# A change to a kernel

A Trainium2 kernel in Tile for eight cores. Each change is traced through the code before it is run; then its result is given, and at the end why.

## The inputs

From the reference program:

~~~python
D_MODEL = 1024
BATCH = 1
SEQ = 512
DEPTH = 1
CHUNK = 64
EPS = 1e-6
LRU_WIDTH = D_MODEL
LRU_HEADS = 8
LRU_HEAD_DIM = LRU_WIDTH // LRU_HEADS
LRU_CONV = 4
LRU_C = 8.0
CONV_WIDTH = D_MODEL
CONV_GROUPS = 8
CONV_K = 3
N_BRANCHES = 2
IN_COLS = 2 * LRU_WIDTH + 3 * CONV_WIDTH + N_BRANCHES * D_MODEL
PEER_HEADS = 8
PEER_NKEYS = 128
PEER_N = PEER_NKEYS * PEER_NKEYS
PEER_DKEY = 256
PEER_HALF = PEER_DKEY // 2
PEER_TOPK = 16
PEER_BLOCK = 128
kernel_name = "hybrid_rglru_shortconv_peer"
_drawn_inputs = setup_float32
def setup_float32(seed: int = 0) -> dict:
    key = jax.random.key(0)
    ks = jax.random.split(key, 20)
    f = jnp.float32
    L = DEPTH
    def nrm(k, shape, scale):
        return jax.random.normal(k, shape, f) * scale
    x = nrm(ks[0], (BATCH, SEQ, D_MODEL), 1.0)
    norm1_g = 1.0 + nrm(ks[1], (L, D_MODEL), 0.02)
    w_in = nrm(ks[2], (L, D_MODEL, IN_COLS), D_MODEL ** -0.5)
    conv_a_w = nrm(ks[3], (L, LRU_CONV, LRU_WIDTH), LRU_CONV ** -0.5)
    conv_a_b = nrm(ks[4], (L, LRU_WIDTH), 0.01)
    w_a = nrm(ks[5], (L, LRU_HEADS, LRU_HEAD_DIM, LRU_HEAD_DIM), LRU_HEAD_DIM ** -0.5)
    b_a = nrm(ks[6], (L, LRU_WIDTH), 0.01)
    w_x = nrm(ks[7], (L, LRU_HEADS, LRU_HEAD_DIM, LRU_HEAD_DIM), LRU_HEAD_DIM ** -0.5)
    b_x = nrm(ks[8], (L, LRU_WIDTH), 0.01)
    a_init = jax.random.uniform(ks[9], (L, LRU_WIDTH), f, 0.9, 0.999)
    sig = a_init ** (1.0 / LRU_C)
    lru_lambda = jnp.log(sig) - jnp.log1p(-sig)
    conv_b_w = nrm(ks[10], (L, CONV_K, CONV_WIDTH), CONV_K ** -0.5)
    w_out = nrm(ks[11], (L, D_MODEL, D_MODEL), D_MODEL ** -0.5)
    norm2_g = 1.0 + nrm(ks[12], (L, D_MODEL), 0.02)
    peer_wq = nrm(ks[13], (L, D_MODEL, PEER_HEADS * PEER_DKEY), D_MODEL ** -0.5)
    peer_subkeys = nrm(ks[14], (L, PEER_HEADS, 2, PEER_NKEYS, PEER_HALF), PEER_HALF ** -0.5)
    peer_u = nrm(ks[15], (L, PEER_N, D_MODEL), D_MODEL ** -0.5)
    peer_v = nrm(ks[16], (L, PEER_N, D_MODEL), PEER_HEADS ** -0.5)
    final_g = 1.0 + nrm(ks[17], (D_MODEL,), 0.02)
    return {"x": x, "norm1_g": norm1_g, "w_in": w_in, "conv_a_w": conv_a_w, "conv_a_b": conv_a_b,
            "w_a": w_a, "b_a": b_a, "w_x": w_x, "b_x": b_x, "lru_lambda": lru_lambda,
            "conv_b_w": conv_b_w, "w_out": w_out, "norm2_g": norm2_g, "peer_wq": peer_wq,
            "peer_subkeys": peer_subkeys, "peer_u": peer_u, "peer_v": peer_v, "final_g": final_g}
def setup_float32(seed=0):
    import zlib
    import numpy as np
    out = dict(_drawn_inputs(seed))
    spreads = {}
    factors = {'b_a': 51.297, 'b_x': 38.198, 'final_g': 8.238}
    for name, (base, spread) in spreads.items():
        noise = np.random.default_rng([zlib.crc32(name.encode()), seed]).standard_normal(out[name].shape)
        drawn = base * np.exp(spread * noise) if base else spread * noise
        out[name] = __import__('jax').numpy.asarray(drawn.astype(out[name].dtype))
    for name, factor in factors.items():
        out[name] = (out[name] * factor).astype(out[name].dtype)
    return out
def setup_inputs():
    return {k: jnp.asarray(v).astype(jnp.bfloat16) for k, v in setup_float32(0).items()}
~~~

## The kernel

This version passes the check below.

~~~python
from concourse import mybir
import concourse.bass as bass
from concourse.masks import make_identity
BF = mybir.dt.bfloat16
F32 = mybir.dt.float32
U32 = mybir.dt.uint32
A = mybir.AluOpType
AF = mybir.ActivationFunctionType
AX = mybir.AxisListType
GROUPS = [list(range(8))]
EPS = 1e-6
def input_shard_spec():
    a = ("core_a", "core_b", "hbm")
    return {
        "conv_a_w": (None, None, a),
        "conv_a_b": (None, a),
        "w_a": (None, a, None, None),
        "b_a": (None, a),
        "w_x": (None, a, None, None),
        "b_x": (None, a),
        "lru_lambda": (None, a),
        "conv_b_w": (None, None, a),
        "peer_wq": (None, None, a),
        "peer_subkeys": (None, a, None, None, None),
        "peer_u": (None, a, None),
        "peer_v": (None, a, None),
    }
def kernel(tc, ins, outs):
    nc = tc.nc
    pid = nc.sync.partition_id()
    out = outs[0][0]
    E = mybir.EngineType
    with tc.sbuf_pool(name="sb", bufs=1) as sb, tc.psum_pool(name="ps", bufs=1) as ps:
        mgr = [sb.tile([128, 8, 32], BF, name=f"mgr{h}") for h in range(2)]
        xall = [sb.tile([128, 8, 8, 32], BF, name=f"xall{h}") for h in range(2)]
        pk = [sb.tile([128, 96], BF, name=f"pk{h}") for h in range(2)]
        gt = [sb.tile([128, 8, 256], BF, name=f"gt{m}") for m in range(4)]
        orx = [sb.tile([64, 8, 256], BF, name=f"orx{m}") for m in range(3)]
        orl = [sb.tile([128, n], BF, name=f"orl{d}") for d, n in enumerate((512, 384, 128))]
        fin = [sb.tile([128, 1024], BF, name=f"fin{m}") for m in range(3)]
        fil = [sb.tile([128, 512], BF, name=f"fil{d}") for d in range(2)]
        shared = [t[:] for t in mgr + xall + pk + gt + orx + orl + fin + fil]
        with tc.collective(replica_groups=GROUPS, shared_outs=shared, sems=21) as cc:
            sems = list(cc.sems)
            def send(dst, src, **how):
                sem = sems.pop(0)
                inc = cc.remote_dma_broadcast_einops(dst, src, remote_sem=sem, **how)
                cc.wait_inc(sem, inc, acquire=[dst])
            K = dict(tc=tc, nc=nc, ins=ins, out=out, sb=sb, ps=ps, pid=pid, send=send, mgr=mgr,
                     xall=xall, pk=pk, gt=gt, orx=orx, orl=orl, fin=fin, fil=fil)
            with tc.manual_schedule(engines={E.PE, E.DVE, E.Activation, E.SP, E.Pool}):
                with tc.sbuf_pool(name="arena", bufs=1) as arena:
                    body(arena=arena, **K)
def rstd(nc, r, ms, nhalf, eps=EPS):
    nc.gpsimd.tensor_scalar(out=r, in0=ms, scalar1=eps, scalar2=None, op0=A.add)
    nc.gpsimd.tensor_tensor(out=r, in0=r, in1=nhalf[0 : r.shape[0], 0:1], op=A.pow)
class At:
    def __init__(self, arena, offset):
        self.arena, self.offset = arena, offset
    def tile(self, shape, dtype, name, bufs=1):
        n = {BF: 2, F32: 4, U32: 4}[dtype]
        for s in shape[1:]:
            n *= s
        n = (n + 31) // 32 * 32
        if not hasattr(self, "seen"):
            self.seen = {}
        if name not in self.seen:
            self.seen[name] = self.offset
            self.offset += n * bufs
        return self.arena.tile(shape, dtype, name=name, bufs=bufs, offset=self.seen[name])
def body(*, tc, nc, ins, out, sb, arena, ps, pid, send, mgr, xall, pk, gt, orx, orl, fin, fil):
    V, S, T, P = nc.vector, nc.scalar, nc.tensor, nc.gpsimd
    ld = nc.sync.dma_start
    a_x, a_w, a_v, ea = At(arena, 0), At(arena, 16384), At(arena, 30720), At(arena, 63488)
    def mm_tile(name="mm", bufs=4):
        return ps.tile([128, 512], F32, name=name, bufs=bufs)
    def tp_tile():
        return ps.tile([128, 8, 128], BF, name="tp", bufs=2)
    lam = ea.tile([1, 128], BF, name="lam")
    nc.scalar.dma_start(out=lam[:], in_=ins["lru_lambda"][:, :])
    a_g = At(arena, 47104)
    g1 = a_g.tile([128, 1024], BF, name="g1")
    nc.scalar.dma_start(out=g1[:], in_=ins["norm1_g"][0:1, :].broadcast_to([128, 1024]))
    rows = ea.tile([10, 128], BF, name="rows")
    nhalf = sb.tile([128, 1], F32, name="nhalf")
    P.memset(nhalf[:], -0.5)
    P.dma_start(out=rows[0:4], in_=ins["conv_a_w"][0])
    P.dma_start(out=rows[7:10], in_=ins["conv_b_w"][0])
    x = a_x.tile([128, 4, 1024], BF, name="x")
    xsrc = ins["x"][0].rearrange("(m p) d -> m p d", p=128)
    win = a_w.tile([128, 8, 7, 128], BF, name="win")
    wsrc = ins["w_in"][0].rearrange("(k p) (s c) -> s p k c", p=128, s=7)
    def ld_x(m):
        ld(out=x[:, m], in_=xsrc[m])
    def ld_w(s):
        ld(out=win[:, :, s], in_=wsrc[s][:, :, bass.ds(pid * 128, 128)])
    ld_x(0)
    ld_x(1)
    ld_w(0)
    ld_w(1)
    ld(out=rows[4:5], in_=ins["conv_a_b"][:, :])
    ld(out=rows[5:6], in_=ins["b_a"][:, :])
    ld(out=rows[6:7], in_=ins["b_x"][:, :])
    ld_x(2)
    wa = ea.tile([128, 2, 128], BF, name="wa")
    ld(out=wa[:, 0], in_=ins["w_a"][0, 0])
    ld(out=wa[:, 1], in_=ins["w_x"][0, 0])
    ld_x(3)
    for s in (4, 2, 3, 5, 6):
        ld_w(s)
    xo = ea.tile([128, 2, 256], BF, name="xo")
    for h in range(2):
        for b in range(4):
            for m in range(2):
                r = b * 32 + m * 16
                ld(out=xo[r : r + 16, h],
                   in_=ins["x"][0][bass.ds(pid * 16 + (2 * h + m) * 128, 16), b * 256 : b * 256 + 256])
    g2T = sb.tile([128, 8], BF, name="g2T")
    ld(out=g2T[:], in_=ins["norm2_g"][0].rearrange("(q k) -> q k", k=8))
    wout = a_v.tile([128, 8, 1024], BF, name="wout")
    wo_src = ins["w_out"][0].rearrange("(k p) d -> p k d", p=128)
    for q in range(4):
        ld(out=wout[:, 2 * q : 2 * q + 2], in_=wo_src[:, 2 * q : 2 * q + 2])
    usrc = ins["peer_u"][0].rearrange("(n i) (b c) -> b i n c", i=32, b=4)
    ur = {}
    def ld_u(e):
        ur[e] = a_v.tile([128, 8, 256], BF, name="ur", bufs=4)
        for b in range(4):
            ld(out=ur[e][b * 32 : b * 32 + 32], in_=usrc[b][:, 8 * e : 8 * e + 8])
    wq = sb.tile([128, 8, 256], BF, name="wq")
    sk = ea.tile([128, 2, 128], BF, name="sk")
    seen = sb.tile([1, 8], BF, name="seen")
    def hold(ap):
        ld(out=seen[:], in_=ap)
    ident = sb.tile([128, 128], BF, name="ident")
    make_identity(nc, ident[:])
    onesb = sb.tile([128, 128], BF, name="onesb")
    V.memset(onesb[:], 1.0)
    onesf = sb.tile([32, 128], F32, name="onesf")
    V.memset(onesf[:], 1.0)
    xap = ea.tile([128, 515], BF, name="xap")
    V.memset(xap[:, 0:3], 0.0)
    cvp = ea.tile([128, 514], BF, name="cvp")
    V.memset(cvp[:, 0:2], 0.0)
    wt = mm_tile("va", 2)
    def warm_up(n):
        for _ in range(n):
            T.matmul(wt[:, 0:128], lhsT=onesb[:], rhs=onesb[:], start=True, stop=True)
    warm_up(18)
    lt = mm_tile()
    T.matmul(lt[:, 0:1], lhsT=lam[:], rhs=onesb[0:1, 0:1], start=True, stop=True)
    sp = ea.tile([128, 1], F32, name="sp")
    S.activation(sp[:], lt[:, 0:1], AF.Softplus, scale=-1.0)
    c4 = ea.tile([128, 1], F32, name="c4")
    V.tensor_scalar(out=c4[:], in0=sp[:], scalar1=-4.0, scalar2=None, op0=A.mult)
    warm_up(28)
    warm = ea.tile([128, 1], F32, name="warm")
    ss = ea.tile([128, 4], F32, name="ss")
    mse = ea.tile([128, 4], F32, name="mse")
    xT = a_x.tile([128, 8, 512], BF, name="xT")
    junk = a_g.tile([128, 1024], BF, name="junk")
    xn, r1 = {}, {}
    def squares(m):
        S.activation(junk[:], x[:, m], AF.Square, scale=1.0 / 32, accum_out=ss[:, m : m + 1])
        r1[m] = mse[:, m : m + 1]
        rstd(nc, r1[m], ss[:, m : m + 1], nhalf)
    def gain(m):
        xn[m] = ea.tile([128, 1024], BF, name="xn", bufs=2)
        V.tensor_tensor(out=xn[m][:], in0=x[:, m], in1=g1[:], op=A.mult)
    def scale(m):
        for d in (0, 512):
            V.tensor_scalar(out=xn[m][:, d : d + 512], in0=xn[m][:, d : d + 512],
                            scalar1=r1[m], scalar2=None, op0=A.mult)
    flipped = {}
    def flip(m, eng):
        tp = flipped[m] = tp_tile()
        for k in range(8):
            T.transpose(tp[:, k], xn[m][:, k * 128 : k * 128 + 128], ident[:])
        if eng is not None:
            flip_out(m, eng)
    def flip_half(m, d, eng):
        dst = xT[:, d : d + 4, m * 128 : m * 128 + 128]
        (V.tensor_copy if eng is V else S.copy)(dst, flipped[m][:, d : d + 4])
    def flip_out(m, eng):
        flip_half(m, 0, eng)
        flip_half(m, 4, eng)
    def proj(s, h, acc):
        for k in range(8):
            T.matmul(acc, lhsT=win[:, k, s], rhs=xT[:, k, h * 256 : h * 256 + 256], start=k == 0,
                     stop=k == 7)
    def f32t(name):
        return ea.tile([128, 256], F32, name=name, bufs=1)
    def bft(name):
        return ea.tile([128, 256], BF, name=name, bufs=1)
    vec = sb.tile([128, 10], F32, name="vec")
    hb = ea.tile([128, 2], F32, name="hb")
    dg = ea.tile([128, 7, 128], BF, name="dg")
    def diag(*cols):
        for q, col in cols:
            V.tensor_scalar(out=dg[:, q], in0=ident[:], scalar1=vec[:, col : col + 1],
                            scalar2=None, op0=A.mult)
    def vectors():
        vt = tp_tile()
        T.transpose(vt[:, 0, 0:10], rows[:], ident[0:10, 0:10])
        V.tensor_copy(vec[:], vt[:, 0, 0:10])
        diag((0, 0), (1, 1), (2, 2), (3, 3))
        P.tensor_scalar(out=hb[:], in0=vec[:, 5:7], scalar1=0.5, scalar2=None, op0=A.mult)
    hh = ea.tile([128, 512], F32, name="hh")
    W = [dict() for _ in range(2)]
    def lru_conv(h):
        w, c = W[h], h * 256
        acc = mm_tile()
        for q in range(4):
            T.matmul(acc[:, 0:256], lhsT=dg[:, q], rhs=xap[:, c + q : c + q + 256], start=q == 0,
                     stop=q == 3)
        w["xc"] = bft(f"xc{h}")
        S.activation(w["xc"][:], acc[:, 0:256], AF.Identity, bias=vec[:, 4:5])
    def lru_gates(h):
        lru_gates_mm(h)
        lru_gates_dve(h)
    def lru_gates_mm(h):
        w = W[h]
        acc = mm_tile()
        for q in range(2):
            T.matmul(acc[:, q * 256 : q * 256 + 256], lhsT=wa[:, q], rhs=w["xc"][:], start=True,
                     stop=True)
        w["tr"], w["ti"] = f32t(f"tr{h}"), f32t(f"ti{h}")
        S.activation(w["tr"][:], acc[:, 0:256], AF.Tanh, scale=0.5, bias=hb[:, 0:1])
        w["tl"], w["al"] = f32t(f"tl{h}"), f32t(f"al{h}")
        S.activation(w["tl"][:], w["tr"][:], AF.Tanh, scale=c4[:], bias=c4[:])
        S.activation(w["al"][:], w["tr"][:], AF.Exp, scale=c4[:], bias=c4[:])
        S.activation(w["ti"][:], acc[:, 256:512], AF.Tanh, scale=0.5, bias=hb[:, 1:2])
    def lru_gates_dve(h):
        w = W[h]
        w["a2"] = f32t(f"a2{h}")
        V.tensor_tensor(out=w["a2"][:], in0=w["al"][:], in1=w["al"][:], op=A.mult)
        V.scalar_tensor_tensor(out=w["a2"][:], in0=w["a2"][:], scalar=1.0, in1=w["tl"][:],
                               op0=A.add, op1=A.mult)
        w["ix"] = f32t(f"ix{h}")
        V.scalar_tensor_tensor(out=w["ix"][:], in0=w["ti"][:], scalar=1.0, in1=w["xc"][:],
                               op0=A.add, op1=A.mult)
    def lru_root(h):
        w = W[h]
        w["sq"] = f32t(f"sq{h}")
        S.activation(w["sq"][:], w["a2"][:], AF.Sqrt, scale=-1.0)
    def lru_scan(h):
        w, c = W[h], h * 256
        V.scalar_tensor_tensor(out=w["ix"][:], in0=w["sq"][:], scalar=0.25, in1=w["ix"][:],
                               op0=A.mult, op1=A.mult)
        V.tensor_tensor_scan(hh[:, c : c + 256], w["al"][:], w["ix"][:],
                             0.0 if h == 0 else hh[:, c - 1 : c], A.mult, A.add)
    pga = ps.tile([128, 512], F32, name="va", bufs=2)
    def gate_in(h):
        w, c = W[h], h * 256
        proj(1, h, pga[:, c : c + 256])
    def gate_poly(h):
        w, c = W[h], h * 256
        w["g3"], w["th"], w["ga"] = f32t(f"g3{h}"), f32t(f"th{h}"), f32t(f"ga{h}")
        V.tensor_copy(w["ga"][:], pga[:, c : c + 256])
        V.tensor_tensor(out=w["g3"][:], in0=w["ga"][:], in1=w["ga"][:], op=A.mult)
        V.tensor_scalar(out=w["g3"][:], in0=w["g3"][:], scalar1=0.044715, scalar2=1.0, op0=A.mult,
                        op1=A.add)
        V.tensor_tensor(out=w["g3"][:], in0=w["g3"][:], in1=w["ga"][:], op=A.mult)
    def gate_tanh(h):
        w = W[h]
        S.activation(w["th"][:], w["g3"][:], AF.Tanh, scale=0.7978845608028654)
    def gate_out(h):
        w = W[h]
        V.scalar_tensor_tensor(out=w["g3"][:], in0=w["th"][:], scalar=1.0, in1=w["ga"][:],
                               op0=A.add, op1=A.mult)
    def xa_in(h):
        acc = mm_tile()
        proj(0, h, acc[:, 0:256])
        S.copy(xap[:, 3 + h * 256 : 259 + h * 256], acc[:, 0:256])
    def cv_in(h):
        cv_in_c(h)
        cv_in_v(h)
    def cv_in_c(h):
        w, c = W[h], h * 256
        acc = mm_tile()
        proj(4, h, acc[:, 0:256])
        w["cb"] = bft(f"cb{h}")
        S.copy(w["cb"][:], acc[:, 0:256])
    def cv_in_v(h):
        w, c = W[h], h * 256
        acc = mm_tile()
        proj(2, h, acc[:, 0:256])
        V.tensor_tensor(out=cvp[:, 2 + c : 258 + c], in0=acc[:, 0:256], in1=w["cb"][:], op=A.mult)
    def cv_conv(h):
        w, c = W[h], h * 256
        w["py"] = mm_tile("va", 2) if h == 0 else mm_tile()
        for q in range(3):
            T.matmul(w["py"][:, 0:256], lhsT=dg[:, 4 + q], rhs=cvp[:, c + q : c + q + 256],
                     start=q == 0, stop=q == 2)
    def cv_out(h):
        w = W[h]
        acc = mm_tile()
        proj(3, h, acc[:, 0:256])
        w["bb"] = bft(f"bb{h}")
        S.copy(w["bb"][:], acc[:, 0:256])
        w["yb"] = f32t(f"yb{h}")
    def cv_mul(h):
        w = W[h]
        V.tensor_tensor(out=w["yb"][:], in0=w["py"][:, 0:256], in1=w["bb"][:], op=A.mult)
    def sig(h, s):
        w = W[h]
        acc = mm_tile()
        proj(s, h, acc[:, 0:256])
        w[s] = f32t(f"sg{s}{h}")
        S.activation(w[s][:], acc[:, 0:256], AF.Tanh, scale=0.5)
    def merge_a(h):
        w = W[h]
        V.scalar_tensor_tensor(out=w["g3"][:], in0=w[5][:], scalar=1.0, in1=w["g3"][:], op0=A.add,
                               op1=A.mult)
    def merge_h(h):
        w, c = W[h], h * 256
        V.tensor_tensor(out=w["g3"][:], in0=w["g3"][:], in1=hh[:, c : c + 256], op=A.mult)
    def merge(h):
        w, c = W[h], h * 256
        V.scalar_tensor_tensor(out=w["yb"][:], in0=w[6][:], scalar=1.0, in1=w["yb"][:], op0=A.add,
                               op1=A.mult)
        mg = ea.tile([128, 8, 32], BF, name="mg", bufs=2)
        V.tensor_tensor(out=mg[:].rearrange("p s (m i) -> p m s i", m=2),
                        in0=w["g3"][:].rearrange("p (m s i) -> p m s i", m=2, s=8),
                        in1=w["yb"][:].rearrange("p (m s i) -> p m s i", m=2, s=8), op=A.add)
        send(mgr[h][:], mg[:], rearrange="R p S f -> S p R f")
        hold(mg[0:1, 0, 0:8])
    uT = sb.tile([128, 4, 16, 128, 2], BF, name="uT")
    def uflip(e):
        src = ur[e // 2][:, e % 2 * 4 : e % 2 * 4 + 4].rearrange("p n c -> p (n c)").bitcast(U32)
        V.transpose(
            out=uT[:, :, e].rearrange("p k n r -> p k (n r)").bitcast(U32).rearrange(
                "p k (n i) -> p k n i", i=32),
            in_=src.rearrange("p (n j k) -> p k n j", n=4, k=4))
    skT = sb.tile([128, 2, 128], BF, name="skT")
    def kflip():
        tp = tp_tile()
        for hf in range(2):
            T.transpose(tp[:, hf], sk[:, hf], ident[:])
        V.tensor_copy(skT[:], tp[:, 0:2])
    xoT = ea.tile([128, 8, 64], BF, name="xoT")
    def oflip():
        V.transpose(out=xoT[:].rearrange("p k (h t) -> p h k t", h=2),
                    in_=xo[:].rearrange("p h (j k) -> p h k j", k=8))
    hh2 = [sb.tile([128, 8, 32], BF, name=f"hh2{h}") for h in range(2)]
    g2b = g2T[:].unsqueeze(2).broadcast_to([128, 8, 32])
    def wo_mm(h):
        w = W[h]
        acc = mm_tile()
        w["wo"] = acc[:, 0:256].rearrange("p (k t) -> p k t", t=32)
        for k in range(8):
            for r in range(8):
                T.matmul(w["wo"][:, k], lhsT=wout[:, r].rearrange("p (q k) -> p k q", k=8)[:, k],
                         rhs=mgr[h][:, r], start=r == 0, stop=r == 7)
    a_ns = At(arena, 0), At(arena, 8192)
    def norm2(h):
        w = W[h]
        hT = a_ns[h].tile([128, 8, 32], F32, name=f"hT{h}")
        V.scalar_tensor_tensor(out=hT[:], in0=w["wo"], scalar=0.5,
                               in1=xoT[:, :, h * 32 : h * 32 + 32], op0=A.mult, op1=A.add)
        hsq = a_ns[h].tile([128, 8, 32], BF, name=f"hsq{h}")
        V.tensor_tensor(out=hsq[:], in0=hT[:], in1=hT[:], op=A.mult)
        hg = a_ns[h].tile([128, 8, 32], F32, name=f"hg{h}")
        V.tensor_tensor(out=hg[:], in0=hT[:], in1=g2b, op=A.mult)
        w["hT"], w["hsq"], w["hg"] = hT, hsq, hg
    def norm2_sum(h, inside):
        w = W[h]
        hT, hsq = w["hT"], w["hsq"]
        sm = mm_tile()
        for k in range(8):
            T.matmul(sm[0:32, 0:1], lhsT=hsq[:, k], rhs=onesb[:, 0:1], start=k == 0, stop=k == 7)
        ms2 = a_ns[h].tile([32, 2], F32, name=f"ms2{h}")
        V.tensor_scalar(out=ms2[:, 0:1], in0=sm[0:32, 0:1], scalar1=1.0 / 1024, scalar2=None,
                        op0=A.mult)
        r2 = ms2[:, 1:2]
        rstd(nc, r2, ms2[:, 0:1], nhalf)
        inside()
        dr = a_ns[h].tile([32, 32], F32, name=f"dr{h}")
        V.tensor_scalar(out=dr[:], in0=ident[0:32, 0:32], scalar1=r2, scalar2=None,
                        op0=A.mult)
        w["dr"] = dr
    def norm2_out(h):
        w = W[h]
        hT, hg, dr = w["hT"], w["hg"], w["dr"]
        bc = mm_tile()
        T.matmul(bc[:, 0:32], lhsT=onesf[:], rhs=dr[:], start=True, stop=True)
        xs = a_ns[h].tile([128, 8, 32], BF, name=f"xs{h}")
        V.tensor_tensor(out=xs[:], in0=hg[:],
                        in1=bc[:, 0:32].unsqueeze(1).broadcast_to([128, 8, 32]), op=A.mult)
        send(xall[h][:].rearrange("p r k f -> p r (k f)"), xs[:].rearrange("p k f -> p (k f)"),
             repeat="R p f -> S p R f")
        hold(xs[0:1, 0, 0:8])
        V.tensor_copy(hh2[h][:], hT[:])
    qT = [sb.tile([128, 2, 2, 128], BF, name=f"qT{h}") for h in range(2)]
    def query(h):
        acc = mm_tile()
        for hf in range(2):
            o = acc[:, hf * 256 : hf * 256 + 256]
            for k in range(8):
                T.matmul(o, lhsT=wq[:, k, hf * 128 : hf * 128 + 128], rhs=xall[h][:, :, k, :],
                         start=k == 0, stop=k == 7)
        for hf in range(2):
            o = acc[:, hf * 256 : hf * 256 + 256]
            S.copy(qT[h][:, hf].rearrange("p m (r i) -> p m r i", i=16),
                   o.rearrange("p (r m i) -> p m r i", r=8, m=2))
    def scores(h):
        sc = mm_tile()[:].rearrange("p (m f n) -> p m f n", m=2, f=2)
        for m in range(2):
            for hf in range(2):
                T.matmul(sc[:, m, hf], lhsT=qT[h][:, hf, m], rhs=skT[:, hf], start=True, stop=True)
        return sc
    a_k = At(arena, 16384)
    def best16(rows):
        for s, t, x, rest in rows:
            V.max(t[:, 0:8], s)
        for s, t, x, rest in rows:
            V.match_replace(rest[:], t[:, 0:8], s, -3.0e38)
        for s, t, x, rest in rows:
            V.max_index(x[:, 0:8], t[:, 0:8], s)
        for s, t, x, rest in rows:
            V.max(t[:, 8:16], rest[:])
        for s, t, x, rest in rows:
            V.max_index(x[:, 8:16], t[:, 8:16], rest[:])
    def topk(h, sc):
        top = sb.tile([128, 2, 2, 16], F32, name="top", bufs=2)
        idx = sb.tile([128, 2, 2, 16], U32, name="idx", bufs=2)
        rows = [(sc[:, m, f], top[:, m, f], idx[:, m, f],
                 a_k.tile([128, 128], F32, name=f"rest{m}{f}")) for m in range(2)
                for f in range(2)]
        best16(rows)
        return top, idx
    def topk_pairs(top, idx):
        idf = sb.tile([128, 2, 2, 16], F32, name="idf", bufs=1)
        V.tensor_scalar(out=idf[:, :, 0], in0=idx[:, :, 0], scalar1=128.0, scalar2=None, op0=A.mult)
        V.tensor_copy(idf[:, :, 1], idx[:, :, 1])
        cand = sb.tile([128, 2, 64], F32, name="cand", bufs=1)
        code = sb.tile([128, 2, 64], F32, name="code", bufs=1)
        for dst, src in ((cand, top), (code, idf)):
            for lo, a0, na, nb in ((0, 0, 1, 16), (16, 1, 3, 8), (40, 4, 4, 4), (56, 8, 8, 1)):
                sh = [128, 2, na, nb]
                V.tensor_tensor(
                    out=dst[:, :, lo : lo + na * nb].rearrange("p m (a b) -> p m a b", b=nb),
                    in0=src[:, :, 0, a0 : a0 + na].unsqueeze(3).broadcast_to(sh),
                    in1=src[:, :, 1, 0:nb].unsqueeze(2).broadcast_to(sh), op=A.add)
        best = sb.tile([128, 2, 16], F32, name="best", bufs=1)
        pos = sb.tile([128, 2, 16], U32, name="pos", bufs=1)
        best16([(cand[:, m], best[:, m], pos[:, m],
                 a_k.tile([128, 128], F32, name=f"rest{m}0")[:, 0:64]) for m in range(2)])
        sh = [128, 2, 16]
        dl = sb.tile(sh, F32, name="dl", bufs=1)
        V.tensor_tensor(out=dl[:], in0=best[:], in1=best[:, :, 0:1].broadcast_to(sh),
                        op=A.subtract)
        th = sb.tile(sh, F32, name="th", bufs=1)
        return dict(dl=dl, th=th, pos=pos, code=code)
    def topk_exp(w):
        S.activation(w["th"][:], w["dl"][:], AF.Tanh, scale=0.5)
    def topk_codes(w):
        sh, pos, code, th = [128, 2, 16], w["pos"], w["code"], w["th"]
        posb = sb.tile(sh, BF, name="posb", bufs=1)
        V.tensor_copy(posb[:], pos[:])
        eq = a_k.tile([128, 2, 64, 16], BF, name="eq")
        prd = a_k.tile([128, 2, 64, 16], F32, name="prd")
        pc = sb.tile(sh, F32, name="pc", bufs=1)
        for m in (1, 0):
            V.tensor_tensor(out=eq[:, m], in0=iot[:, 0:64],
                            in1=posb[:, m].unsqueeze(1).broadcast_to([128, 64, 16]),
                            op=A.is_equal)
            (P if m else V).tensor_tensor(
                out=prd[:, m], in0=eq[:, m],
                in1=code[:, m].unsqueeze(2).broadcast_to([128, 64, 16]), op=A.mult)
        for m in range(2):
            V.tensor_reduce(out=pc[:, m], in_=prd[:, m].rearrange("p c k -> p k c"), axis=AX.X,
                            op=A.add)
        pci = sb.tile([128, 2, 2, 16], U32, name="pci", bufs=1)
        ijg = sb.tile([128, 2, 3, 16], BF, name="ijg", bufs=2)
        V.tensor_copy(pci[:, 0], pc[:])
        V.tensor_scalar(out=pci[:, 1], in0=pci[:, 0], scalar1=127, scalar2=None,
                        op0=A.bitwise_and)
        V.tensor_scalar(out=pci[:, 0], in0=pci[:, 0], scalar1=7, scalar2=None,
                        op0=A.logical_shift_right)
        V.tensor_copy(ijg[:, :, 0:2].rearrange("p m c k -> p c m k"), pci[:])
        den = sb.tile(sh, F32, name="den", bufs=1)
        V.tensor_scalar(out=den[:], in0=th[:], scalar1=-1.0, scalar2=1.0, op0=A.mult, op1=A.add)
        rden = sb.tile(sh, F32, name="rden", bufs=1)
        V.reciprocal(rden[:], den[:])
        ex = sb.tile(sh, F32, name="ex", bufs=1)
        V.scalar_tensor_tensor(out=ex[:], in0=th[:], scalar=1.0, in1=rden[:], op0=A.add,
                               op1=A.mult)
        zz = sb.tile([128, 2], F32, name="zz", bufs=1)
        V.tensor_reduce(out=zz[:], in_=ex[:], axis=AX.X, op=A.add)
        rz = sb.tile([128, 2], F32, name="rz", bufs=1)
        V.reciprocal(rz[:], zz[:])
        V.tensor_tensor(out=ijg[:, :, 2], in0=ex[:], in1=rz[:].unsqueeze(2).broadcast_to(sh),
                        op=A.mult)
        return ijg
    def picks(h, ijg):
        tq = tp_tile()
        for m in range(2):
            T.transpose(tq[0:48, m], ijg[:, m].rearrange("p c k -> p (c k)"), ident[:])
        psd = sb.tile([48, 8, 2, 16], BF, name="psd", bufs=2)
        S.copy(psd[:].rearrange("p s m i -> p m s i"),
               tq[0:48, 0:2].rearrange("p m (s i) -> p m s i", i=16))
        if h == 0:
            hold(psd[0:1, 0, 0, 0:8])
        send(pk[h][:], psd[:].rearrange("p s m i -> p s (m i)"),
             rearrange="R (c k) S f -> S (R k) (c f)", sizes={"c": 3})
    la = At(arena, 63488)
    onehot = {}
    def gates(m):
        ijg = pk[m // 2][:].rearrange("p (c m i) -> p c m i", m=2, c=3)[:, :, m % 2]
        bc = lambda c: ijg[:, c].unsqueeze(1).broadcast_to([128, 128, 16])
        oa = la.tile([128, 128, 16], BF, name="oa", bufs=2)
        ob = la.tile([128, 128, 16], BF, name="ob", bufs=2)
        V.tensor_tensor(out=ob[:], in0=iot[:], in1=bc(1), op=A.is_equal)
        V.tensor_tensor(out=oa[:], in0=iot[:], in1=bc(0), op=A.is_equal)
        (P if m % 2 else V).tensor_tensor(out=oa[:], in0=oa[:], in1=bc(2), op=A.mult)
        onehot[m] = oa, ob
    gss = {}
    def gmat(m, qs=range(4)):
        oa, ob = onehot[m]
        if m not in gss:
            gss[m] = la.tile([128, 8, 16, 16], BF, name="gs", bufs=2)
        gs = gss[m]
        for q in qs:
            gp = mm_tile()[:].rearrange("p (t i) -> p t i", t=4)
            for t in range(4):
                T.matmul(gp[:, t], lhsT=ob[:, :, 4 * q + t], rhs=oa[:, :, 4 * q + t],
                         start=True, stop=True)
            S.copy(gs[:, :, :, 4 * q : 4 * q + 4].rearrange("p s i t -> p t (s i)"), gp)
        if qs[-1] == 3:
            send(gt[m][:], gs[:].rearrange("p s i t -> p s (i t)"),
                 rearrange="R p S f -> S p R f")
    act = [At(arena, 8192 * h).tile([128, 16, 256], BF, name=f"act{h}") for h in range(2)]
    def ublock(h, e):
        acc = mm_tile()
        for q in range(2):
            for k in range(8):
                T.matmul(acc[:, q * 256 : q * 256 + 256], lhsT=uT[:, k // 2, e + q, :, k % 2],
                         rhs=xall[h][:, :, k, :], start=k == 0, stop=k == 7)
        S.activation(act[h][:, e : e + 2].rearrange("p e t -> p (e t)"), acc[:],
                     AF.Gelu_apprx_tanh)
    hps = {}
    def gated(m):
        hp = la.tile([128, 16, 128], BF, name="hp", bufs=3)
        V.tensor_tensor(
            out=hp[:].rearrange("p e (r i) -> p e r i", i=16),
            in0=act[m // 2][:].rearrange("p e (r m i) -> p e r m i", r=8, m=2)[:, :, :, m % 2],
            in1=gt[m][:].rearrange("p r (e i) -> p e r i", i=16), op=A.mult)
        hps[m] = hp
    def vblock(m, inside):
        hp = hps[m]
        os = la.tile([128, 1024], BF, name="os", bufs=2)
        acc = [mm_tile("va", 2) if m % 2 == 0 else mm_tile() for _ in range(2)]
        for e in range(16):
            for d in range(2):
                T.matmul(acc[d][:], lhsT=hp[:, e], rhs=v[e // 8][:, e % 8, d * 512 : d * 512 + 512],
                         start=e == 0, stop=e == 15)
            inside(e)
        S.copy(os[:, 0:512], acc[0][:])
        V.tensor_copy(os[:, 512:1024], acc[1][:])
        send(orx[m][:], os[:], rearrange="R (S i) (c f) -> S (c i) R f", sizes={"c": 4})
    PARTS = (0, 512), (512, 384), (896, 128)
    def vblock_last(m, inside):
        hp = hps[m]
        os = la.tile([128, 1024], BF, name="os", bufs=2)
        for d, (c, n) in enumerate(PARTS):
            acc = mm_tile()
            for e in range(16):
                T.matmul(acc[:, 0:n], lhsT=hp[:, e], rhs=v[e // 8][:, e % 8, c : c + n],
                         start=e == 0, stop=e == 15)
                inside(d, e)
            S.copy(os[:, c : c + n], acc[:, 0:n])
            send(orl[d][:], os[:, c : c + n], rearrange="R (S i) f -> S (R i) f")
        hold(os[0:1, 1016:1024])
    ys = {}
    a_y = At(arena, 16384)
    def resid(m, d):
        if m not in ys:
            ys[m] = [mm_tile() for _ in range(2)]
        c = m % 2 * 16
        o = ys[m][d][0:16].rearrange("p (q k) -> p k q", k=8)
        for k in range(8):
            T.matmul(o[:, k], lhsT=hh2[m // 2][:, k, c : c + 16],
                     rhs=ident[:, d * 64 : d * 64 + 64], start=k == 0, stop=False,
                     skip_group_check=True)
    fin_t = {}
    def fin_sum(m, d):
        if d == 0:
            fin_t[m] = (a_y.tile([16, 1024], BF, name="yo"), a_y.tile([16, 1024], F32, name="yg"),
                        la.tile([16, 5], F32, name="s3"), a_y.tile([16, 512], BF, name="yj"))
        yo, yg, s3, yj = fin_t[m]
        c, n = PARTS[d]
        y = ys[m][c // 512][0:16, c % 512 : c % 512 + n]
        T.matmul(y, lhsT=sel[:], rhs=orl[d][:], start=False, stop=True, skip_group_check=True)
        S.activation(yj[:, 0:n], y, AF.Square, scale=1.0 / 32, accum_out=s3[:, d : d + 1])
        V.tensor_tensor(out=yg[:, c : c + n], in0=y, in1=gf[:, c : c + n], op=A.mult)
        if d == 1:
            P.tensor_scalar(out=s3[:, 3:4], in0=s3[:, 0:1], scalar1=s3[:, 1:2], scalar2=EPS,
                            op0=A.add, op1=A.add)
    def fin_out(m):
        yo, yg, s3, yj = fin_t[m]
        r3 = s3[:, 4:5]
        S.activation(r3, s3[:, 2:3], AF.Sqrt, bias=s3[:, 3:4])
        V.reciprocal(r3, r3)
        for a, b in (0, 512), (512, 640):
            V.tensor_scalar(out=yo[:, a:b], in0=yg[:, a:b], scalar1=r3, scalar2=None, op0=A.mult)
        S.activation(yo[:, 640:1024], yg[:, 640:1024], AF.Copy, scale=r3)
        for d in range(2):
            send(fil[d][:], yo[:, d * 512 : d * 512 + 512], repeat="R i f -> S (R i) f")
        for d in range(2):
            ld(out=out[m * 128 : m * 128 + 128, d * 512 : d * 512 + 512], in_=fil[d][:])
    hr = {}
    dummy = sb.tile([16, 1], F32, name="dummy")
    def hflip(h):
        ht = la.tile([128, 256], BF, name="ht", bufs=2)
        V.transpose(out=ht[:].rearrange("p (j k) -> p k j", k=8),
                    in_=hh2[h][:])
        for m in range(2 * h, 2 * h + 2):
            if m < 3:
                hr[m] = la.tile([64, 256], BF, name="hr", bufs=3)
                for c in range(4):
                    r = c * 32 + m % 2 * 16
                    ld(out=hr[m][c * 16 : c * 16 + 16], in_=ht[r : r + 16])
    def row_sum(m):
        y = a_y.tile([64, 256], F32, name="ry", bufs=2)
        V.tensor_reduce(out=y[:], in_=orx[m][:].rearrange("p r f -> p f r"), axis=AX.X, op=A.add)
        V.tensor_tensor(out=y[:], in0=y[:], in1=hr[m][:], op=A.add)
        yj = a_y.tile([64, 256], BF, name="rj", bufs=2)
        sq = la.tile([64, 3], F32, name="rsq", bufs=2)
        S.activation(yj[:], y[:], AF.Square, scale=1.0 / 32, accum_out=sq[:, 0:1])
        V.tensor_tensor(out=y[:], in0=y[:], in1=gfc[:], op=A.mult)
        fin_t[m] = y, sq
    def row_out(m):
        y, sq = fin_t[m]
        o = mm_tile()
        T.matmul(o[0:64, 0:1], lhsT=selc[:], rhs=sq[:, 0:1], start=True, stop=True)
        V.tensor_scalar(out=sq[:, 1:2], in0=o[0:64, 0:1], scalar1=EPS, scalar2=None, op0=A.add)
        P.tensor_tensor(out=sq[:, 2:3], in0=sq[:, 1:2], in1=nhalf[0:64], op=A.pow)
        yo = a_y.tile([64, 256], BF, name="ro", bufs=2)
        V.tensor_scalar(out=yo[:], in0=y[:], scalar1=sq[:, 2:3], scalar2=None, op0=A.mult)
        send(fin[m][:], yo[:], repeat="R (c i) f -> S (R i) (c f)", sizes={"c": 4})
        if m < 2:
            store(m)
    def store(m):
        ld(out=out[m * 128 : m * 128 + 128, :], in_=fin[m][:])
    squares(0)
    squares(1)
    S.activation(warm[:], sp[:], AF.Exp, scale=-1.0)
    gain(0)
    gain(1)
    scale(0)
    flip(0, None)
    scale(1)
    flip(1, None)
    for m in range(2):
        flip_half(m, 0, V)
        flip_half(m, 4, S)
    squares(2)
    xa_in(0)
    gain(2)
    vectors()
    gate_in(0)
    squares(3)
    scale(2)
    lru_conv(0)
    flip(2, None)
    gain(3)
    diag((4, 7), (5, 8), (6, 9))
    lru_gates_mm(0)
    iot = sb.tile([128, 128, 16], BF, name="iot")
    scale(3)
    P.iota(iot[:], [[1, 128], [0, 16]], base=0, channel_multiplier=0,
           allow_small_or_imprecise_dtypes=True)
    cv_in_c(0)
    gate_poly(0)
    gate_tanh(0)
    flip(3, None)
    lru_gates_dve(0)
    cv_in_v(0)
    flip_out(2, V)
    lru_root(0)
    cv_out(0)
    cv_conv(0)
    lru_scan(0)
    gate_out(0)
    flip_out(3, V)
    cv_mul(0)
    sig(0, 5)
    merge_a(0)
    merge_h(0)
    sig(0, 6)
    merge(0)
    xa_in(1)
    ld_u(0)
    ld_u(1)
    ld(out=wq[:], in_=ins["peer_wq"][0].rearrange("(q k) c -> q k c", k=8))
    ld(out=sk[:], in_=ins["peer_subkeys"][0, 0].rearrange("h n k -> n h k"))
    ld_u(2)
    gate_in(1)
    gate_poly(1)
    lru_conv(1)
    cv_in_c(1)
    oflip()
    cv_in_v(1)
    wo_mm(0)
    norm2(0)
    lru_gates_mm(1)
    cv_out(1)
    norm2_sum(0, lambda: uflip(0))
    gate_tanh(1)
    cv_conv(1)
    sig(1, 5)
    uflip(1)
    norm2_out(0)
    lru_gates_dve(1)
    lru_root(1)
    sig(1, 6)
    kflip()
    uflip(2)
    ld_u(3)
    query(0)
    lru_scan(1)
    gate_out(1)
    merge_a(1)
    merge_h(1)
    cv_mul(1)
    merge(1)
    uflip(3)
    ld_u(4)
    sc0 = scores(0)
    ublock(0, 0)
    uflip(4)
    uflip(5)
    t0 = topk(0, sc0)
    ld_u(5)
    ld_u(6)
    ublock(0, 2)
    wo_mm(1)
    norm2(1)
    uflip(6)
    uflip(7)
    ublock(0, 4)
    w0 = topk_pairs(*t0)
    norm2_sum(1, lambda: uflip(8))
    ublock(0, 6)
    norm2_out(1)
    ld_u(7)
    uflip(9)
    uflip(10)
    uflip(11)
    sel = sb.tile([128, 16], BF, name="sel")
    with nc.allow_low_precision(reason="0/1 sums are exact"):
        V.tensor_reduce(out=sel[:], in_=ident[:].rearrange("p (r i) -> p i r", i=16),
                        axis=AX.X, op=A.add)
    selc = sb.tile([64, 64], F32, name="selc")
    V.tensor_copy(selc[:].rearrange("p (c i) -> p c i", c=4),
                  sel[0:64].unsqueeze(1).broadcast_to([64, 4, 16]))
    ublock(0, 8)
    for e in range(12, 16):
        uflip(e)
    topk_exp(w0)
    v = [At(arena, 30720 + 16384 * n).tile([128, 8, 1024], BF, name=f"v{n}") for n in range(2)]
    vsrc = ins["peer_v"][0].rearrange("(e j) d -> j e d", j=128)
    def ld_v(e):
        ld(out=v[e // 8][:, e % 8 : e % 8 + 2], in_=vsrc[:, e : e + 2])
    hold(uT[0:1, 0, 15, 0:4].rearrange("p a b -> p (a b)"))
    for e in range(0, 8, 2):
        ld_v(e)
    ijg0 = topk_codes(w0)
    ublock(0, 10)
    query(1)
    sc1 = scores(1)
    t1 = topk(1, sc1)
    ublock(0, 12)
    w1 = topk_pairs(*t1)
    ublock(0, 14)
    picks(0, ijg0)
    topk_exp(w1)
    ijg1 = topk_codes(w1)
    for e in range(8, 16, 2):
        ld_v(e)
    gf = a_y.tile([16, 1024], BF, name="gf")
    ld(out=gf[:], in_=ins["final_g"][:].rearrange("(o d) -> o d", o=1).broadcast_to([16, 1024]))
    gfc = a_y.tile([64, 256], BF, name="gfc")
    for c in range(4):
        ld(out=gfc[c * 16 : c * 16 + 16],
           in_=ins["final_g"][c * 256 : c * 256 + 256].rearrange("(o d) -> o d", o=1).broadcast_to(
               [16, 256]))
    for p in range(8):
        ublock(1, 2 * p)
        if p == 0:
            gates(0)
            gates(1)
        if p == 2:
            picks(1, ijg1)
        if p == 3:
            hflip(0)
            hflip(1)
        if p >= 4:
            gmat(p // 2 - 2, range(p % 2 * 2, p % 2 * 2 + 2))
    gates(2)
    gated(0)
    gates(3)
    gated(1)
    def under_gates(e):
        if 4 <= e < 8:
            gmat(2, range(e - 4, e - 3))
        if e >= 12:
            gmat(3, range(e - 12, e - 11))
    vblock(0, under_gates)
    gated(2)
    def under_rows(m):
        def inside(e):
            if e == 3:
                row_sum(m)
            if e == 13:
                row_out(m)
        return inside
    vblock(1, under_rows(0))
    gated(3)
    vblock(2, under_rows(1))
    def under(d, e):
        if (d, e) == (0, 3):
            row_sum(2)
        if (d, e) == (1, 7):
            row_out(2)
        if (d, e) == (1, 8):
            S.activation(dummy[:], nhalf[0:16], AF.Sqrt, scale=-1.0)
        if (d, e) == (2, 8):
            resid(3, 0)
    vblock_last(3, under)
    store(2)
    fin_sum(3, 0)
    resid(3, 1)
    fin_sum(3, 1)
    fin_sum(3, 2)
    fin_out(3)
~~~

## The check

Each version is built for the chip and then run in the instruction-level simulator with its race detector on. The run must end, and the outputs must be finite and agree with the reference within bounds. A version can fail by a data race, a semaphore race, a deadlock, NaN or inf, wrong values, a read of memory that it has not written, or a refusal by the build. The simulator fills memory that was never written with NaN and refuses most reads of bytes that still belong to an earlier tile. Tile gives a tile its slot at its first write; tiles of one tag take their slots in the order in which the code first writes them, while other ready work may be reordered; a deadlock over slots is found when the kernel is built.

## Change 1, to the kernel above

~~~diff
--- before.py
+++ after.py
@@ -109,12 +109,9 @@
     for s in (4, 2, 3, 5, 6):
         ld_w(s)
     xo = ea.tile([128, 2, 256], BF, name="xo")
-    for h in range(2):
-        for b in range(4):
-            for m in range(2):
-                r = b * 32 + m * 16
-                ld(out=xo[r : r + 16, h],
-                   in_=ins["x"][0][bass.ds(pid * 16 + (2 * h + m) * 128, 16), b * 256 : b * 256 + 256])
+    for m in range(4):
+        ld(out=xo[:].rearrange("(b m i) h c -> b m i h c", b=4, m=2)[:, m % 2, :, m // 2],
+           in_=ins["x"][0][bass.ds(pid * 16 + m * 128, 16), :].rearrange("i (b c) -> b i c", b=4))
     g2T = sb.tile([128, 8], BF, name="g2T")
     ld(out=g2T[:], in_=ins["norm2_g"][0].rearrange("(q k) -> q k", k=8))
     wout = a_v.tile([128, 8, 1024], BF, name="wout")
@@ -390,7 +387,8 @@
         send(xall[h][:].rearrange("p r k f -> p r (k f)"), xs[:].rearrange("p k f -> p (k f)"),
              repeat="R p f -> S p R f")
         hold(xs[0:1, 0, 0:8])
-        V.tensor_copy(hh2[h][:], hT[:])
+    def hh2_out(h):
+        V.tensor_copy(hh2[h][:], W[h]["hT"][:])
     qT = [sb.tile([128, 2, 2, 128], BF, name=f"qT{h}") for h in range(2)]
     def query(h):
         acc = mm_tile()
@@ -429,19 +427,28 @@
                 for f in range(2)]
         best16(rows)
         return top, idx
+    SLOTS = (0, 0, 1, 16), (16, 1, 3, 8), (40, 4, 4, 4), (56, 8, 8, 1)
+    first = sb.tile([128, 16, 16], BF, name="first")
+    dd = sb.tile([128, 2, 2, 16], BF, name="dd")
+    idp = sb.tile([128, 2, 17], BF, name="idp")
+    def slot_tables():
+        last = 0
+        for lo, a0, na, nb in SLOTS:
+            P.iota(first[:, a0 : a0 + na], [[nb, na], [0, 16]], base=lo, channel_multiplier=0,
+                   allow_small_or_imprecise_dtypes=True)
+            P.memset(dd[:, :, 1, a0 : a0 + 1], float(lo - last))
+            if na > 1:
+                P.memset(dd[:, :, 1, a0 + 1 : a0 + na], float(nb))
+            last = lo + (na - 1) * nb
+        P.memset(idp[:, :, 0:1], 0.0)
     def topk_pairs(top, idx):
-        idf = sb.tile([128, 2, 2, 16], F32, name="idf", bufs=1)
-        V.tensor_scalar(out=idf[:, :, 0], in0=idx[:, :, 0], scalar1=128.0, scalar2=None, op0=A.mult)
-        V.tensor_copy(idf[:, :, 1], idx[:, :, 1])
         cand = sb.tile([128, 2, 64], F32, name="cand", bufs=1)
-        code = sb.tile([128, 2, 64], F32, name="code", bufs=1)
-        for dst, src in ((cand, top), (code, idf)):
-            for lo, a0, na, nb in ((0, 0, 1, 16), (16, 1, 3, 8), (40, 4, 4, 4), (56, 8, 8, 1)):
-                sh = [128, 2, na, nb]
-                V.tensor_tensor(
-                    out=dst[:, :, lo : lo + na * nb].rearrange("p m (a b) -> p m a b", b=nb),
-                    in0=src[:, :, 0, a0 : a0 + na].unsqueeze(3).broadcast_to(sh),
-                    in1=src[:, :, 1, 0:nb].unsqueeze(2).broadcast_to(sh), op=A.add)
+        for lo, a0, na, nb in SLOTS:
+            sh = [128, 2, na, nb]
+            V.tensor_tensor(
+                out=cand[:, :, lo : lo + na * nb].rearrange("p m (a b) -> p m a b", b=nb),
+                in0=top[:, :, 0, a0 : a0 + na].unsqueeze(3).broadcast_to(sh),
+                in1=top[:, :, 1, 0:nb].unsqueeze(2).broadcast_to(sh), op=A.add)
         best = sb.tile([128, 2, 16], F32, name="best", bufs=1)
         pos = sb.tile([128, 2, 16], U32, name="pos", bufs=1)
         best16([(cand[:, m], best[:, m], pos[:, m],
@@ -451,34 +458,38 @@
         V.tensor_tensor(out=dl[:], in0=best[:], in1=best[:, :, 0:1].broadcast_to(sh),
                         op=A.subtract)
         th = sb.tile(sh, F32, name="th", bufs=1)
-        return dict(dl=dl, th=th, pos=pos, code=code)
+        return dict(dl=dl, th=th, pos=pos, idx=idx)
     def topk_exp(w):
         S.activation(w["th"][:], w["dl"][:], AF.Tanh, scale=0.5)
     def topk_codes(w):
-        sh, pos, code, th = [128, 2, 16], w["pos"], w["code"], w["th"]
+        sh, pos, idx, th = [128, 2, 16], w["pos"], w["idx"], w["th"]
+        ijg = sb.tile([128, 2, 3, 16], BF, name="ijg", bufs=2)
+        V.tensor_copy(idp[:, :, 1:17], idx[:, :, 0])
+        ib = sb.tile(sh, BF, name="ib", bufs=1)
+        V.tensor_copy(ib[:], idx[:, :, 1])
         posb = sb.tile(sh, BF, name="posb", bufs=1)
         V.tensor_copy(posb[:], pos[:])
-        eq = a_k.tile([128, 2, 64, 16], BF, name="eq")
-        prd = a_k.tile([128, 2, 64, 16], F32, name="prd")
-        pc = sb.tile(sh, F32, name="pc", bufs=1)
-        for m in (1, 0):
-            V.tensor_tensor(out=eq[:, m], in0=iot[:, 0:64],
-                            in1=posb[:, m].unsqueeze(1).broadcast_to([128, 64, 16]),
-                            op=A.is_equal)
-            (P if m else V).tensor_tensor(
-                out=prd[:, m], in0=eq[:, m],
-                in1=code[:, m].unsqueeze(2).broadcast_to([128, 64, 16]), op=A.mult)
+        V.tensor_tensor(out=dd[:, :, 0], in0=idp[:, :, 1:17], in1=idp[:, :, 0:16], op=A.subtract)
+        ge = a_k.tile([128, 2, 16, 16], BF, name="ge")
+        prd = a_k.tile([128, 2, 2, 16, 16], BF, name="prd")
+        V.tensor_tensor(out=ge[:], in0=posb[:].unsqueeze(2).broadcast_to([128, 2, 16, 16]),
+                        in1=first[:].unsqueeze(1).broadcast_to([128, 2, 16, 16]), op=A.is_ge)
         for m in range(2):
-            V.tensor_reduce(out=pc[:, m], in_=prd[:, m].rearrange("p c k -> p k c"), axis=AX.X,
+            V.tensor_tensor(out=prd[:, m], in0=ge[:, m].unsqueeze(1).broadcast_to([128, 2, 16, 16]),
+                            in1=dd[:, m].unsqueeze(3).broadcast_to([128, 2, 16, 16]), op=A.mult)
+        ab = sb.tile([128, 2, 2, 16], F32, name="ab", bufs=1)
+        V.tensor_reduce(out=ab[:].rearrange("p m c k -> p (m c) k"),
+                        in_=prd[:].rearrange("p m c a k -> p (m c) k a"), axis=AX.X, op=A.add)
+        V.tensor_tensor(out=posb[:], in0=posb[:], in1=ab[:, :, 1], op=A.subtract)
+        V.tensor_copy(ijg[:, :, 0], ab[:, :, 0])
+        V.tensor_tensor(out=ge[:], in0=posb[:].unsqueeze(2).broadcast_to([128, 2, 16, 16]),
+                        in1=iot[:, 0:16].unsqueeze(1).broadcast_to([128, 2, 16, 16]),
+                        op=A.is_equal)
+        V.tensor_tensor(out=ge[:], in0=ge[:], in1=ib[:].unsqueeze(3).broadcast_to([128, 2, 16, 16]),
+                        op=A.mult)
+        with nc.allow_low_precision(reason="one index below 128"):
+            V.tensor_reduce(out=ijg[:, :, 1], in_=ge[:].rearrange("p m b k -> p m k b"), axis=AX.X,
                             op=A.add)
-        pci = sb.tile([128, 2, 2, 16], U32, name="pci", bufs=1)
-        ijg = sb.tile([128, 2, 3, 16], BF, name="ijg", bufs=2)
-        V.tensor_copy(pci[:, 0], pc[:])
-        V.tensor_scalar(out=pci[:, 1], in0=pci[:, 0], scalar1=127, scalar2=None,
-                        op0=A.bitwise_and)
-        V.tensor_scalar(out=pci[:, 0], in0=pci[:, 0], scalar1=7, scalar2=None,
-                        op0=A.logical_shift_right)
-        V.tensor_copy(ijg[:, :, 0:2].rearrange("p m c k -> p c m k"), pci[:])
         den = sb.tile(sh, F32, name="den", bufs=1)
         V.tensor_scalar(out=den[:], in0=th[:], scalar1=-1.0, scalar2=1.0, op0=A.mult, op1=A.add)
         rden = sb.tile(sh, F32, name="rden", bufs=1)
@@ -696,6 +707,8 @@
     ld(out=wq[:], in_=ins["peer_wq"][0].rearrange("(q k) c -> q k c", k=8))
     ld(out=sk[:], in_=ins["peer_subkeys"][0, 0].rearrange("h n k -> n h k"))
     ld_u(2)
+    ld_u(3)
+    slot_tables()
     gate_in(1)
     gate_poly(1)
     lru_conv(1)
@@ -717,7 +730,6 @@
     sig(1, 6)
     kflip()
     uflip(2)
-    ld_u(3)
     query(0)
     lru_scan(1)
     gate_out(1)
@@ -726,14 +738,13 @@
     cv_mul(1)
     merge(1)
     uflip(3)
-    ld_u(4)
     sc0 = scores(0)
     ublock(0, 0)
     uflip(4)
     uflip(5)
     t0 = topk(0, sc0)
+    ld_u(4)
     ld_u(5)
-    ld_u(6)
     ublock(0, 2)
     wo_mm(1)
     norm2(1)
@@ -741,10 +752,11 @@
     uflip(7)
     ublock(0, 4)
     w0 = topk_pairs(*t0)
+    ld_u(6)
+    ld_u(7)
     norm2_sum(1, lambda: uflip(8))
     ublock(0, 6)
     norm2_out(1)
-    ld_u(7)
     uflip(9)
     uflip(10)
     uflip(11)
@@ -758,6 +770,8 @@
     ublock(0, 8)
     for e in range(12, 16):
         uflip(e)
+    hh2_out(0)
+    hh2_out(1)
     topk_exp(w0)
     v = [At(arena, 30720 + 16384 * n).tile([128, 8, 1024], BF, name=f"v{n}") for n in range(2)]
     vsrc = ins["peer_v"][0].rearrange("(e j) d -> j e d", j=128)
~~~

### Trace

1. The diff, in order.
 a. `xo` load: sixteen DMAs become four, with a destination view of dims (b, i, c).
 b. `norm2_out`: the copy into `hh2[h]` moves to a new `hh2_out(h)`, reading `W[h]["hT"]`.
 c. `SLOTS`, tiles `first`, `dd`, `idp` in `sb`, and `slot_tables` on Pool.
 d. `topk_pairs` loses `idf` and `code`; it returns `idx`.
 e. `topk_codes` rewritten: `ge`, `prd` in `a_k`; `ab`, `ib` in `sb`; `pc`, `pci`, `eq` go.
 f. `ld_u(3..7)` moved, name `ur`, 4 slots; `slot_tables()` is called after them.
 g. `hh2_out(0)` and `hh2_out(1)` are called after the last `uflip`, before `topk_exp(w0)`.

2. Hunk a: does the destination name the same bytes? Index `[:, m % 2, :, m // 2]` leaves b (32 partitions per step, 4), i (1 partition per step, 16), c (256). Row = b*32 + (m%2)*16 + i, h = m//2. For m = 3 this gives rows b*32+16.., h = 1, and source rows pid*16+384, columns b*256. The old loop at h=1, m=1 gives the same. As flat indexing the values agree.
 But the non-leading dim i steps whole partitions. The Trainium skill's DMA page says that an SBUF-side pattern of this kind builds and runs but mis-addresses, because the partition comes from dim 0 only, later steps staying inside that partition's row. An exemption exists for a destination walked through a shape register, and nothing printed shows that this one is. Under the rule, only partitions 0, 32, 64, 96 (plus 16) receive data, and the rest of `xo` is unwritten when `oflip` reads it. Whether the simulator models this, or `dma_start` splits the pattern, is not printed. This remains a possible fault that would show while running.

3. Hunk c, values. `first` by slot: a=0 gives 0; a=1..3 give 16, 24, 32; a=4..7 give 40, 44, 48, 52; a=8..15 give 56..63. The row `dd[:, :, 1]`: a=0 is 0; a=1 is 16-0 = 16, then 8, 8, `last` = 32; a=4 is 40-32 = 8, then 4s, `last` = 52; a=8 is 56-52 = 4, then 1s. Prefix sums give 16, 24, 32, 40, ..., 52, 56, ..., 63, equal to `first`. All are exact in bfloat16. `idp[:, :, 0:1]` is set to 0. Pool writes SBUF only, which is legal.

4. Hunks d and e. `ge[a,k]` = (pos[k] >= first[a]). Summing `ge * dd[0]` telescopes to the index at slot a, with differences between -127 and 127, exact; the sum goes to F32 `ab`. Summing `ge * dd[1]` gives first[a], so `posb - ab[:, :, 1]` is b, 0..15. For pos = 30: a = 2, first = 24, b = 6; correct, as block (16, 1, 3, 8) puts 30 at row 1+1, column 6. Then `iot[:, 0:16] == posb` times `ib` leaves one index below 128, exact in bfloat16, under `allow_low_precision`. Shapes: `ge[:, m].unsqueeze(1)` broadcasts over c, and `dd[:, m].unsqueeze(3)` over k. `iot` is written by Pool's iota early on. Values close.
 Space: `a_k` holds 2048 bytes of `rest`, then 1024 for `ge` and 2048 for `prd`, ending at 21504, below 30720. In `sb`, additions (512+128+96+256+64) are under what `idf`, `code`, `pc` and `pci` (1152) release. Closed.

5. Hunk f: does any `ld_u` wait on a later flip? Slots: `ur[4]` reuses `ur[0]`, whose readers are `uflip(0)` and `uflip(1)`, both earlier. `ur[5]` needs `uflip(2)`, `uflip(3)`; `ur[6]` needs `uflip(4)`, `uflip(5)`; `ur[7]` needs `uflip(6)`, `uflip(7)`. All precede the moved calls, and `uflip(8)`, reading `ur[4]`, follows `ld_u(4)`. Closed.

6. Hunks b and g: do the bytes of `hT` survive until the moved copy? `a_ns = At(arena, 0), At(arena, 8192)` puts `hT0` at arena bytes 0..1023. `act = [At(arena, 8192 * h).tile([128, 16, 256], ...)` puts `act0` at bytes 0..8191. So `act0` covers `hT0`.
 The first write of `act0` is the Gelu in `ublock(0, 0)`, right after `sc0 = scores(0)`. Formerly the last read of `hT0` was the copy in `norm2_out(0)`, before it. Now the last read is `hh2_out(0)`, after `ublock(0, 8)` and `uflip(12..15)`. Since a tile's release depends on all its accessors, the Gelu of `ublock(0, 0)` on ScalarE must wait for `hh2_out(0)` on VectorE, many calls later.
 For h = 1, `act1` is first written in `ublock(1, 0)`, after `hh2_out(1)`; that one is harmless.

7. Is that wait only a delay, or does it close a cycle? The pool is under `manual_schedule`, so each engine's program keeps the printed order. Tag "mm" has 4 slots. From `scores(0)`, in order of first write:
 - `sc0`: slot a, freed by `topk(0, sc0)` on VectorE.
 - `ublock(0, 0)`: slot b, freed by its Gelu.
 - `ublock(0, 2)`: slot c, freed by its Gelu.
 - `wo_mm(1)`: slot d, freed by `norm2(1)`.
 - `ublock(0, 4)`: slot a again, available after `topk`.
 - `sm` in `norm2_sum(1)`: fifth after `sc0`, slot b.
 Slot d may be free first after `norm2(1)`; could `sm` take d instead of b? If any free slot may be used, `sm` takes d, and the next tile must be examined.

8. Following that freer reading: with ScalarE stopped, the accumulators of `ublock(0, 0)`, `(0, 2)`, `(0, 4)` hold three slots for good. `sm` takes the fourth and is freed by the VectorE `tensor_scalar` into `ms2`. Next is `ublock(0, 6)`, which takes the fourth and is never freed. Then `bc` in `norm2_out(1)` needs a slot and none is left. VectorE's `xs` product in `norm2_out(1)` reads `bc`, and it precedes `hh2_out(0)`. So the circle is: Gelu of `ublock(0, 0)` waits for `hh2_out(0)`; that waits in VectorE order for `norm2_out(1)`; that waits for `bc`; `bc` waits for an "mm" slot; that waits for a Gelu. Under strict rotation the circle closes two tiles earlier, at `sm`. Both ways it closes on every schedule.

9. Could the arena instead hand over the bytes without waiting? Then `hh2_out(0)` would read `act0` bytes, a read of another tile's data. The slot rule states that a tile's slot comes at its first write once free, with releases after all accessors, so the waiting form applies, and such a cycle is found when the kernel is built.

10. Weighing. The new arithmetic, space and `ur` order hold. The `xo` destination is suspect on hardware, yet it shows only at run time or by a refusal not printed. The cycle of steps 6 to 8 is certain and appears at build: `act0` at offset 0 waits for the moved copy of `hT0`, which sits behind PSUM tiles that need ScalarE. The forecast is a deadlock.

Verdict before the run: it deadlocks (chance of passing: 4 in 100).

### Result

The version deadlocked.

~~~text
concourse.bass_interp.DeadlockException: Deadlock detected!
Tile act0_260 (needed by I-770, InstActivation from kernel.py::551) is waiting for a slot of tag 'offset=0 bytes=8192 bufs=1 align_bytes=32' of pool 'arena' (bufs=1); live tiles on the bytes of that tag's free slots: hT0_624.
Tile mm_984 (needed by I-985, InstMatmult from kernel.py::383) is waiting for a slot of tag 'mm' (without tag= or offset=, a tile's tag is its name) of pool 'ps' (bufs=4); all of that tag's slots are held by mm_753, mm_809, mm_900, mm_966.
If the tiles on a line above must be live at the same time, raise bufs= for their tag or give some of them another tag.
If tiles on the same bytes must be live at the same time, give one of them other bytes, for example with offset= or a larger ring window.
Core 0, ins I-826, InstActivation from kernel.py::551 deadlocked waiting for instruction I-770, InstActivation from kernel.py::551 to start in instruction I-826
Core 0, ins I-917, InstActivation from kernel.py::551 deadlocked waiting for instruction I-826, InstActivation from kernel.py::551 to start in instruction I-917
Core 0, ins I-987, InstTensorTensor from kernel.py::385 deadlocked waiting for instruction I-985, InstMatmult from kernel.py::383 to complete in instruction I-987
Core 0, ins I-988, InstRemoteDMABroadcastHostgenTriggerAnt from kernel.py::47 deadlocked waiting for instruction I-987, InstTensorTensor from kernel.py::385 to complete in instruction I-988
Core 0, ins I-989, InstRemoteWaitInc from kernel.py::48 deadlocked waiting for instruction I-988, InstRemoteDMABroadcastHostgenTriggerAnt from kernel.py::47 to complete in instruction I-989
Core 0, ins I-990, InstDMACopy from kernel.py::131 deadlocked waiting for instruction I-987, InstTensorTensor from kernel.py::385 to complete in instruction I-990
Core 0, ins I-991, InstStreamTranspose from kernel.py::328 deadlocked waiting for instruction I-987, InstTensorTensor from kernel.py::385 to start in instruction I-991
[cut]
~~~

## Trying a fix

Steps 6 to 8 of the trace found it: `act0_260` cannot take its 8192 bytes at offset 0 while `hT0_624` is live, and `mm_984`, the `bc` that I-985 writes, stops VectorE at I-987 before `hh2_out(0)`. The repair tried here ends `hT0` on VectorE before `ublock(0, 0)`.

~~~diff
--- before.py
+++ after.py
@@ -739,4 +739,5 @@
     merge(1)
     uflip(3)
+    hh2_out(0)
     sc0 = scores(0)
     ublock(0, 0)
@@ -771,5 +772,4 @@
     for e in range(12, 16):
         uflip(e)
-    hh2_out(0)
     hh2_out(1)
     topk_exp(w0)
~~~

`hh2_out(0)` now follows `uflip(3)`, so the Gelu of `ublock(0, 0)` gets its bytes without `bc`, and the four "mm" slots turn over as before the change. `hh2_out(1)` may stay late, because `act1` is first written in `ublock(1, 0)`. No tile or byte is added. The deadlock may have hidden one risk: the four `xo` loads step partitions in a later dimension, which could give wrong values or NaN. Chance of passing: 77 in 100.

The patched version was refused by the build.

~~~text
ValueError: I-160: the build refuses the DMA traced at kernel.py:113. Dim 1 of its destination access pattern on xo_159, [[16384, 4], [512, 16], [1, 256]] ([step, count] in elements), steps 1 partition, but only dim 0's step may select partitions of SB. Step partitions in dim 0 only: reorder the other side of the copy instead, or issue one DMA for each step of dim 1.
~~~

### A second try, on top of the first

The first cause was right about the deadlock, which this message no longer shows; the refusal is another fault, one that step 2 of the trace suspected and the deadlock hid. I-160 comes from the `xo` load of change 1. Its destination has b stepping 32 partitions (16384 elements of rows of 512), then i stepping one row, [512, 16], in dim 1, where only dim 0 may select partitions. A repair must let only dim 0 of each DMA's destination step partitions; one run of partitions for each DMA does that. For fixed b and m, rows b * 32 + m * 16 onward are 16 neighbours, and h moves inside the row. Source row pid * 16 + (2 * h + m) * 128 + i splits as h * 256 + (pid * 16 + m * 128 + i). Eight DMAs thus carry both halves each and keep the aim of fewer loads. The other changed lines issue no DMA of this form.

~~~diff
--- before.py
+++ after.py
@@ -110,7 +110,10 @@
         ld_w(s)
     xo = ea.tile([128, 2, 256], BF, name="xo")
-    for m in range(4):
-        ld(out=xo[:].rearrange("(b m i) h c -> b m i h c", b=4, m=2)[:, m % 2, :, m // 2],
-           in_=ins["x"][0][bass.ds(pid * 16 + m * 128, 16), :].rearrange("i (b c) -> b i c", b=4))
+    xosrc = ins["x"][0].rearrange("(h q) d -> q h d", h=2)
+    for b in range(4):
+        for m in range(2):
+            r = b * 32 + m * 16
+            ld(out=xo[r : r + 16],
+               in_=xosrc[bass.ds(pid * 16 + m * 128, 16), :, b * 256 : b * 256 + 256])
     g2T = sb.tile([128, 8], BF, name="g2T")
     ld(out=g2T[:], in_=ins["norm2_g"][0].rearrange("(q k) -> q k", k=8))
~~~

Each destination is now [16, 2, 256] with partitions in dim 0 alone, and the eight loads cover all 128 rows and both halves that `oflip` reads. The source slice has the same shape; its largest row start, 7 * 16 + 128 = 240, leaves 16 rows within 256. New risks are the run-time slice on a rearranged source, a form already used by `ld_w`, and a fault in the rewritten `topk_codes` that neither stop would have shown. Chance of passing: 84 in 100.

The patched version passed the check.

The pass confirms both cures together: `hT0` ends before `ublock(0, 0)`, and each `xo` load steps partitions in dim 0 alone. The patched version was not run on a chip. It cures both faults. It gives up part of the delay of `hh2_out(0)`: the copy is still later than in the first kernel, but on VectorE it now stands ahead of `topk(0, sc0)`. It has eight `xo` loads where the change had four. `hh2_out(1)` stays late. The pass covers the rewritten `topk_codes`, though no run tested that hunk alone.

## Why change 1 failed

The rule that decides the deadlock is Tile's: of tiles placed by offset that overlap, first writes keep program order, and each waits for the last use of the tiles written earlier on its bytes. Before the change `V.tensor_copy(hh2[h][:], hT[:])` stood inside `norm2_out`, so for h = 0 it preceded the first write of `act0` in the code. The change puts that last use behind the product that reads `bc` in `norm2_out(1)`, and the four slots that `bc` could take are held by tiles that only the waiting Gelus free.

The second fault has a rule of its own, stated by the build's message and by the Trainium skill's DMA page: only dim 0 of an SBUF-side DMA pattern may select partitions. The page exempts a destination walked through a DGE shape register, but the pattern in the message has fixed steps and counts and is refused. On the chip the later steps would stay inside the partition's row and address the wrong bytes. The sixteen loads of the first kernel kept to the rule, since `xo[r : r + 16, h]` is one run of sixteen partitions.

On a chip. The build stops while the instructions are being ordered, so no program exists and nothing reaches a chip.

The trace in hindsight. Step 6 decided the first failure: `act0` over `hT0` with the last read moved behind `ublock(0, 0)`. Step 8's reading with any free slot is the one that the message bears out. The strict rotation of step 7, which would stop at `sm`, did not occur.

Step 2's doubt about `xo` was right. The destination is neither split nor let through: the build refuses it once the deadlock is gone. The step left that open, and step 10 counted it as showing "only at run time or by a refusal not printed". A verdict of failure could therefore have rested on two faults. The patched version no longer has that view.

Step 1 f is false: "`slot_tables()` is called after them". The call follows `ld_u(3)` and stands before `gate_in(1)`, ahead of `ld_u(4)` to `ld_u(7)`. Its "`ld_u(3..7)` moved" is also too wide: `ld_u(5)` is an unchanged line of the diff, and only the calls around it moved. Nothing later used either. The `sb` sums of step 4 (1056 added, 1152 released) recount correctly.

To carry over. When a tile's last read moves later, check which tile is laid over its bytes through `offset=` and whether that tile's first write is now ahead of the read. If so, follow the waiting engine to whatever only it can free, here PSUM slots, and see whether the moved read stands behind something that needs it. When several DMAs are merged into one, check that only dim 0 of the SBUF side steps partitions; a first failure can hide this second one.
